# A change to a kernel

A Trainium2 kernel in raw Bass. Each change is traced through the code before it is run; then its result is given, and at the end why.

## The inputs

From the reference program:

~~~python
D_MODEL = 1024
BATCH = 1
SEQ = 128
DEPTH = 2
DEC_BATCH = 1
DEC_SEQ = 512
PAST_LEN = 128
GRID_W = 64
HEAD_DIM = 64
FNET_GROUPS = 8
FNET_GROUP_DIM = 64
FNET_WIDTH = FNET_GROUPS * FNET_GROUP_DIM
CONV_WIDTH = 512
CONV_K = 31
ATTN_HEADS = 8
ATTN_KV_HEADS = 2
ATTN_GROUP = ATTN_HEADS // ATTN_KV_HEADS
ATTN_Q = ATTN_HEADS * HEAD_DIM
ATTN_KV = ATTN_KV_HEADS * HEAD_DIM
WIN_HEADS = 8
WIN_KV_HEADS = 2
WIN_GROUP = WIN_HEADS // WIN_KV_HEADS
WIN_Q = WIN_HEADS * HEAD_DIM
WIN_KV = WIN_KV_HEADS * HEAD_DIM
WINDOW = 128
Q_BLOCK = 128
ROPE_THETA = 10000.0
N_BRANCH = 4
IN_SIZES = (FNET_WIDTH, 2 * CONV_WIDTH, ATTN_Q, ATTN_KV, ATTN_KV, WIN_Q, WIN_KV, WIN_KV, N_BRANCH * D_MODEL)
IN_COLS = sum(IN_SIZES)
N_KEYS = 128
N_EXPERTS = N_KEYS * N_KEYS
PEER_HEADS = 8
PEER_QDIM = 256
PEER_HALF = PEER_QDIM // 2
PEER_TOPK = 16
PEER_CHUNK = 128
EPS = 1e-6
NEG_INF = -1e30
kernel_name = "hybrid_diffusion_prefix_peer_step"
~~~

The reference program's inputs, by name, type and shape:

~~~text
x_prompt: float32 [1, 128, 1024]
x_sample: float32 [1, 512, 1024]
cache_attn_k: float32 [1, 2, 128, 2, 64]
cache_attn_v: float32 [1, 2, 128, 2, 64]
cache_win_k: float32 [1, 2, 128, 2, 64]
cache_win_v: float32 [1, 2, 128, 2, 64]
c: float32 [1, 1024]
c_ctx: float32 [1024]
norm1_g: float32 [2, 1024]
norm2_g: float32 [2, 1024]
w_ada: float32 [2, 1024, 6144]
b_ada: float32 [2, 6144]
w_in: float32 [2, 1024, 7168]
b_gate: float32 [2, 4, 1024]
w_fourier_out: float32 [2, 512, 1024]
conv_dw: float32 [2, 31, 512]
conv_b: float32 [2, 512]
conv_ln_g: float32 [2, 512]
conv_ln_b: float32 [2, 512]
w_conv_out: float32 [2, 512, 1024]
q_norm_g: float32 [2, 64]
k_norm_g: float32 [2, 64]
w_attn_out: float32 [2, 512, 1024]
win_sink: float32 [2, 8]
w_win_out: float32 [2, 512, 1024]
w_out: float32 [2, 1024, 1024]
w_peer_q: float32 [2, 1024, 2048]
peer_subkeys: float32 [2, 2, 128, 128]
peer_u: float32 [2, 16384, 1024]
peer_v: float32 [2, 16384, 1024]
final_norm_g: float32 [1024]
~~~

## The kernel

This version passes the check below. Parts that the changes do not touch are left out, as marked.

~~~python
from contextlib import ExitStack
import numpy as np
import concourse.bass as bass
from concourse import mybir
F32 = mybir.dt.float32
I32 = mybir.dt.int32
U32 = mybir.dt.uint32
ALU = mybir.AluOpType
ACT = mybir.ActivationFunctionType
AX = mybir.AxisListType
P = 128
D = 1024
DEPTH = 2
KD = D // P
TILES = 5
TOK = TILES * P
LAT = TOK - P
HALF = TOK // 2
HEADS, KVH, HD = 8, 2, 64
GROUP = HEADS // KVH
UNITS = 2 * HEADS
TAPS = 31
PAD = TAPS // 2
CONV = 512
CJ = CONV // P
SPAN = P + 2 * PAD + LAT
CPAD = SPAN + 2 * PAD
EXPERTS = 16384
PH = 8
TOPK = 16
SLOTS = PH * TOPK
EPS = 1e-6
SCALE = HD ** -0.5
NEG = -1e30 / SCALE
N_MOD, N_CP, N_QP, N_MG, N_OP, N_PQ = 24, 4, 8, 32, 4, 8
AT_CP = N_MOD
AT_QP = AT_CP + N_CP
AT_MG = AT_QP + N_QP
AT_OP = AT_MG + N_MG
AT_PQ = AT_OP + N_OP
LOADS = AT_PQ + N_PQ
WS = 4
SLOT_W = 2048
ROW = 2 * D
RING = 10
NG = 4
GROUPS = SLOTS // NG
N_GROUPS = TILES * GROUPS
PE_G = NG - 1
DIAGS = 2 * PE_G
PP = {}
_o = 0
for _n, _w in (("n1", KD), ("n2", KD), ("bada", 48), ("bg", 32), ("cw", CJ * TAPS), ("cb", CJ), ("lg", CJ), ("lb", CJ)):
    PP[_n] = (_o, _w)
    _o += _w
PPW = _o
class Sig:
    def __init__(self, sem, per, first):
        self.sem, self.per, self.first = sem, per, first
    def at(self, layer, n):
        return layer * self.per + (n + self.first)
class Small:
    def __init__(self, a):
        self.hs = a[:, 0:256]
        self.cand = a[:, 256:512]
        self.EQ = a[:, 512:1024].rearrange("p (c k a) -> p c k a", c=2, k=TOPK)
        self.sv = a[:, 1024:1056].rearrange("p (c k) -> p c k", c=2)
        self.si = a[:, 1056:1088].bitcast(U32).rearrange("p (c k) -> p c k", c=2)
# ... lines 69 to 75 left out
SMALL = 1264
def program(nc, ws, cst, tabs, masks, ppd, cvec, rowd, fing, skd, kcd, vcd, tables, xin,
            y_out, nk_out):
    with ExitStack() as ctx:
        def sb(name, shape, dt=F32):
            return ctx.enter_context(nc.sbuf_tensor(name, shape, dt))
        def sig(name, per=1, first=0):
            return Sig(ctx.enter_context(nc.semaphore(name)), per, first)
        x = sb("x", [P, TILES, D])
        hT = sb("hT", [P, KD, TOK])
        A = sb("A", [P, 2560 + 1792 + 6400])
        Fin = A[:, 0:2560].rearrange("p (t n) -> p t n", t=TILES)
        V = A[:, 2560:4352].rearrange("p (b n) -> p b n", b=7)
        TM = A[:, 4352:10752].rearrange("p (t n) -> p t n", t=TILES)
        SC = A[:, 0:10240].rearrange("p (t h k) -> p t h k", t=TILES, h=UNITS)
        M = sb("M", [P, TILES * D])
        convh = M[:, 0:CJ * CPAD].rearrange("p (j n) -> p j n", j=CJ)
        SQ = M[:, 0:CJ * SPAN].rearrange("p (j n) -> p j n", j=CJ)
        G = M[:, 2880:4160].rearrange("p (c n) -> p c n", c=2)
        RSTD = M[:, 4192:4192 + SPAN]
        Pb = [M[:, i * 640:(i + 1) * 640] for i in range(2)]
        PT = [M[:, 1280 + i * 640:1280 + (i + 1) * 640] for i in range(2)]
        MK = M[:, 2560:3584]
        QO = M[:, 3584:4608]
        mT = M[:, :].rearrange("p (k n) -> p k n", k=KD)
        h2 = M[:, :].rearrange("p (t n) -> p t n", t=TILES)
        B = sb("B", [P, 10240 + WS * SLOT_W])
        BR = B[:, 0:10240].rearrange("p (b j n) -> p b j n", b=4, j=CJ)
        YC = B[:, 5120:5120 + CJ * SPAN].rearrange("p (j n) -> p j n", j=CJ)
        Wt = [B[:, 10240 + s * SLOT_W:10240 + (s + 1) * SLOT_W] for s in range(WS)]
        XS = [B[:, 0:1024], B[:, 1024:2048]]
        JX = B[:, 3584:4608]
        AR = B[:, 0:6 * 256]
        QS = [B[:, 2048 + i * 640:2048 + (i + 1) * 640] for i in range(2)]
        R = sb("R", [P, 5376])
        ring = [B[:, i * ROW:(i + 1) * ROW] for i in range(RING - 1)] + [R[:, 0:ROW]]
        CS = R[:, 0:4096].rearrange("p (c t n) -> p c t n", c=2, t=4)
        C1, S1 = R[:, 4096:4224], R[:, 4224:4352]
        qT = R[0:64, 0:2048].rearrange("p (u n) -> p u n", u=UNITS)
        kTa = R[0:64, 2048:3584].rearrange("p (v n) -> p v n", v=KVH)
        kTw = R[0:64, 3584:5376].rearrange("p (v n) -> p v n", v=KVH)
        nrm = [R[:, 4400 + i * 50:4450 + i * 50] for i in range(3)]
        grow = R[:, 0:4096].rearrange("p (v s n) -> p v s n", v=2, s=2)
        EI = R[:, 4096:4096 + TILES * SLOTS].bitcast(I32)
        GT = R[:, 4736:4736 + TILES * SLOTS]
        T = sb("T", [P, 640])
        QN = [T[:, 0:512], M[:, 4608:5120]]
        SG = [TM[:, 0, 0:640], TM[:, 0, 640:1280]]
        PR = TM[:, 1, 0:640]
        hf = hT[:, :, :].rearrange("p k n -> p (k n)")
        acc = [hf[:, 0:1024], hf[:, 1024:2048]]
        early, steady = Small(R[:, 0:SMALL]), Small(hf[:, 2048:2048 + SMALL])
        diag = [hf[:, 3840 + i * P:3840 + (i + 1) * P] for i in range(DIAGS)]
        dots, gel = T[:, 0:2 * SLOTS], T[:, 2 * SLOTS:4 * SLOTS]
        cs = sb("cs", [P, 4, P])
        ident, onesD, BC, BSn = [cs[:, i, :] for i in range(4)]
# ... lines 132 to 137 left out
        skT = sb("skT", [P, 2, P])
        wgt = skT[:, :, :].rearrange("p c n -> p (c n)")
        adaT = sb("adaT", [P, 48, 2])
        aff = sb("aff", [P, 2, 4, KD])
        s1 = sb("s1", [P, 4 * TILES])
        sm = sb("sm", [P, 8, 2])
        ps = ctx.enter_context(nc.psum_tensor("ps", [P, 8, 512], F32))
# ... lines 145 to 196 left out
        ot_ev = sig("ot_ev", TILES, 1)
        rw_dg = sig("rw_dg", 8)
        rw_ps = sig("rw_ps", 8)
        rw_ev = sig("rw_ev", 8, 2)
        mg_g = sig("mg_g", N_MG)
        mg_sg = sig("mg_sg", N_MG)
        mg_ev = sig("mg_ev", N_MG, 2)
        mg_m = sig("mg_m", KD)
        op_ps = sig("op_ps", TILES - 1)
        op_x = sig("op_x", TILES)
        h2_ps = sig("h2_ps", TILES)
        h2_ev = sig("h2_ev", TILES)
        sk_in = sig("sk_in", 16)
        pq_ps = sig("pq_ps", UNITS // 2)
        pq_q = sig("pq_q", UNITS)
        pq_sp = sig("pq_sp", UNITS)
        pq_s = sig("pq_s", UNITS, 2)
        ei_ok = sig("ei_ok", TILES * PH)
        got = [sig(f"got{b}", 16 * N_GROUPS * NG // RING) for b in range(RING)]
        g_exp = sig("g_exp", TILES)
        u_done = sig("u_done", N_GROUPS)
        u_act = sig("u_act", N_GROUPS)
        wgt_ok = sig("wgt_ok", N_GROUPS)
        diag_ok = sig("diag_ok", N_GROUPS * PE_G)
        dve_used = sig("dve_used", N_GROUPS)
        pe_used = sig("pe_used", N_GROUPS * PE_G, DIAGS)
        tile_done = sig("tile_done", TILES)
        early_ok = sig("early_ok", 1)
        nk_done = sig("nk_done", 16 * 4)
        f_g = sig("f_g")
        f_ss = sig("f_ss")
        f_sq = sig("f_sq")
        f_y = sig("f_y")
        out_done = sig("out_done")
        block = ctx.enter_context(nc.Block())
        @block.sync
        def _(sp):
            for dst, src in ((x[:, :, :], xin.rearrange("(t p) n -> p t n", p=P)),
                             (cs[:, :, :], cst[:, 0:512].rearrange("p (c n) -> p c n", c=4)),
                             (rope[:, :, :, :], cst[:, 512:1024].rearrange("p (c t n) -> p c t n", c=2, t=4)),
                             (io[:, :], cst[:, 1024:1024 + 2 * TOPK + DEPTH]),
                             (pp[:, :, :], ppd.rearrange("p (l n) -> p l n", l=DEPTH)),
                             (cT[:, :, 0:2], cvec.rearrange("p (k s) -> p k s", k=KD)),
                             (row[:, :, :], rowd.partition_broadcast(P))):
                sp.dma_start(dst, src).then_inc(cst_in.sem, 16)
            for l in range(0, DEPTH):
                sp.wait_ge(layer_done.sem, layer_done.at(l, 0))
                sp.dma_start(R[:, 0:4352], tabs[:, :]).then_inc(tab_in.sem, 16)
                sp.dma_start(skT[:, :, :], skd[bass.ds(l * P, P), :].rearrange("p (c n) -> p c n", c=2))\
                    .then_inc(sk_in.sem, 16)
                def load(n, s, width):
                    sp.wait_ge(w_used.sem, w_used.at(l, n + 1 - WS))
                    sp.dma_start(Wt[s][:, 0:width], ws[bass.ds((l * LOADS + n) * P, P), 0:width])\
                        .then_inc(w_in[s].sem, 16)
                for q in range(0, AT_MG // WS):
                    for s in range(WS):
                        load(q * WS + s, s, SLOT_W)
                sp.wait_ge(fo_ops.sem, fo_ops.at(l, CJ))
                sp.wait_ge(ln_o.sem, ln_o.at(l, 1))
                sp.dma_start(MK, masks[:, :]).then_inc(kv_in.sem, 16)
                sp.dma_start(kTa[:, :, 4 * P:5 * P], kcd[bass.ds(l * 2 * HD, HD), :]
                             .rearrange("p (v n) -> p v n", v=KVH)).then_inc(kv_in.sem, 16)
                sp.dma_start(kTw[:, :, 6 * P:7 * P], kcd[bass.ds(l * 2 * HD + HD, HD), :]
                             .rearrange("p (v n) -> p v n", v=KVH)).then_inc(kv_in.sem, 16)
                sp.dma_start(V[:, 6, :], vcd[bass.ds(l * P, P), :]).then_inc(kv_in.sem, 16)
                sp.wait_ge(kq_ok.sem, kq_ok.at(l, 1))
                for i, src in enumerate((TM[:, 0, 512:640], V[:, 0, 0:128], TM[:, 0, 1152:1280], V[:, 0, 128:256])):
                    sp.dma_start(nk_out[bass.ds((l + i * DEPTH) * P, P), :], src).then_inc(nk_done.sem, 16)
                for q in range(AT_MG // WS, AT_OP // WS):
                    for s in range(WS):
                        load(q * WS + s, s, 12 * P)
                for q in range(AT_OP // WS, LOADS // WS):
                    for s in range(WS):
                        load(q * WS + s, s, SLOT_W)
            sp.wait_ge(layer_done.sem, DEPTH + 1)
            sp.dma_start(R[:, 0:D], fing.partition_broadcast(P)).then_inc(f_g.sem, 16)
            sp.wait_ge(f_y.sem, TILES)
            sp.dma_start(y_out.rearrange("(t p) n -> p t n", p=P), h2).then_inc(out_done.sem, 16)
            sp.wait_ge(out_done.sem, 16)
            sp.wait_ge(nk_done.sem, 64 * DEPTH)
        @block.gpsimd
        def _(pool):
            for l in range(0, DEPTH):
                pool.wait_ge(layer_done.sem, layer_done.at(l, 0))
                pool.memset(convh, 0.0)
                pool.memset(V[:, 5, :], 0.0).then_inc(pads.sem, 1)
                pool.wait_ge(fo_ops.sem, fo_ops.at(l, CJ))
                pool.memset(kTw[:, :, 5 * P:6 * P], 0.0).then_inc(pads.sem, 1)
                def queries(n):
                    flat = A[:, 4352:10752]
                    pool.tensor_copy(QN[0], flat[:, bass.ds(n * 1280 + 640, 512)])
                    pool.tensor_copy(QN[1], flat[:, bass.ds(n * 1280, 512)]).then_inc(qs_ok.sem, 1)
                pool.wait_ge(kq_ok.sem, kq_ok.at(l, 1))
                pool.wait_ge(ln_n.sem, ln_n.at(l, 1))
                queries(0)
                for n in range(1, TILES):
                    pool.wait_ge(qt_ps.sem, qt_ps.at(l, n))
                    queries(n)
                pool.wait_ge(pq_s.sem, pq_s.at(l, UNITS))
                for n in range(N_GROUPS * NG):
                    if n % TOPK == 0:
                        pool.wait_ge(ei_ok.sem, ei_ok.at(l, n // TOPK + 1))
                    if n >= RING:
                        g, i = divmod(n - RING, NG)
                        if i == 0:
                            pool.wait_ge(dve_used.sem, dve_used.at(l, g + 1))
                        else:
                            pool.wait_ge(pe_used.sem, pe_used.at(l, g * PE_G + i))
                    if n == RING - 1:
                        pool.wait_ge(early_ok.sem, early_ok.at(l, 1))
                    pool.indirect_dma_start(
                        out=ring[n % RING], out_offset=None, in_=tables[:, :],
                        in_offset=bass.IndirectOffsetOnAxis(ap=EI[:, n:n + 1], axis=0),
                    ).then_inc(got[n % RING].sem, 16)
        @block.tensor
        def _(pe):
            def arrived(l, n, s):
                pe.wait_ge(w_in[s].sem, w_in[s].at(l, (n + 1) * 16))
            def norm_transposes(l, first):
                for t in range(TILES):
                    bk = 4 + (t % 2) * 2
                    pe.wait_ge(n_xs.sem, n_xs.at(l, first + t + 1))
                    if t >= 2:
                        pe.wait_ge(n_ht.sem, n_ht.at(l, first + t - 1))
                    for k in range(KD):
                        last = pe.transpose(ps[:, bk + k // 4, (k % 4) * P:(k % 4 + 1) * P], XS[t % 2][:, k * P:(k + 1) * P], ident)
                    last.then_inc(n_tp.sem, 1)
            pe.sem_inc(w_used.sem, WS)
            pe.wait_ge(silu_c.sem, 1)
            pe.wait_ge(c_pad.sem, 1)
            psm = ps[:, :, :].rearrange("p b n -> p (b n)")
            for l in range(0, DEPTH):
# ... lines 329 to 358 left out
                for q in range(0, N_QP // WS):
                    for s in range(WS):
                        arrived(l, q + AT_QP // WS, s)
                        for t in range(TILES):
                            g = s * TILES + t
                            pe.wait_ge(qp_ev.sem, qp_ev.at(l, q * WS * TILES + g + 1 - 4))
                            for k in range(KD):
                                last = pe.matmul(ps[:, g % 4, 0:256], hT[:, k, t * P:(t + 1) * P],
                                                 Wt[s][:, k * 256:(k + 1) * 256], start=(k == 0), stop=(k == KD - 1))
                            last.then_inc(qp_ps.sem if t < TILES - 1 else w_used.sem, 1)
                pe.wait_ge(qp_ev.sem, qp_ev.at(l, N_QP * TILES))
                pe.wait_ge(tab_in.sem, tab_in.at(l, 16))
                h = SPAN // 2
                def channel_means(src, bank0):
                    for bank in range(2):
                        for j in range(CJ):
                            last = pe.matmul(ps[:, bank0 + bank, 0:h], onesD, src[:, j, bank * h:(bank + 1) * h],
                                             start=(j == 0), stop=(j == CJ - 1))
                    return last
                pe.wait_ge(cv_y.sem, cv_y.at(l, 1))
                channel_means(YC, 2).then_inc(ln_mp.sem, 1)
# ... lines 380 to 404 left out
                def attention(n, t):
# ... lines 406 to 430 left out
                    def transpose_part(u, i):
                        split = dve_blocks(t, u)
                        bank, o = (4, i) if i < split else (5, i - split)
                        return pe.transpose(ps[:, bank, o * P:(o + 1) * P], Pb[u % 2][:, i * P:(i + 1) * P], ident)
                    def value_part(u, i):
                        c = (u % HEADS) // GROUP * HD + windowed(u) * P
                        if t is None:
                            values = V[:, 0, c:c + HD]
                        elif not windowed(u):
                            values = V[:, (1, 2, 3, 4, 6)[i], c:c + HD]
                        elif i < 3:
                            values = A[:, 2560:4352][:, bass.ds((t + i) * 256 + c, HD)]
                        else:
                            values = V[:, 6, c:c + HD]
                        return pe.matmul(ps[:, 6 + u % 2, 0:HD], PT[u % 2][:, i * P:(i + 1) * P], values,
                                         start=(i == 0), stop=(i == blocks(t, u) - 1))
                    def transposes_and_values(u):
# ... lines 448 to 452 left out
                        pe.wait_ge(a_pd.sem, a_pd.at(l, u0 + u))
                        if nt and u < 2:
                            pe.wait_ge(ot_ev.sem, ot_ev.at(l, n))
                        if nv:
# ... lines 457 to 474 left out
                    last.then_inc(ot_ps.sem, 1)
                attention(0, None)
                pe.wait_ge(kv_in.sem, kv_in.at(l, 64))
                pe.wait_ge(pads.sem, pads.at(l, 2))
# ... lines 479 to 528 left out
                for q in range(0, N_PQ // WS):
                    def key_scores(i):
                        hp = q * 8 + i
                        pe.wait_ge(pq_q.sem, pq_q.at(l, hp + 1))
                        pe.wait_ge(pq_s.sem, pq_s.at(l, hp - 1))
                        for t in range(TILES):
                            last = pe.matmul(ps[:, (i % 2) * 2 + t // 4, (t % 4) * P:(t % 4 + 1) * P],
                                             QS[i % 2][:, t * P:(t + 1) * P], skT[:, i % 2, :], start=True, stop=True)
                        last.then_inc(pq_sp.sem, 1)
                    for i in range(8):
                        s = i // 2
                        if i % 2 == 0:
                            arrived(l, q + AT_PQ // WS, s)
                        for b in range(2):
                            for k in range(KD):
                                c = k * 256 + (i % 2) * P
                                last = pe.matmul(ps[:, 4 + (i % 2) * 2 + b, 0:HALF], Wt[s][:, c:c + P],
                                                 hT[:, k, b * HALF:(b + 1) * HALF], start=(k == 0), stop=(k == KD - 1))
                        last.then_inc(w_used.sem if i % 2 else pq_ps.sem, 1)
                        if i:
                            key_scores(i - 1)
                    key_scores(7)
                for g in range(N_GROUPS):
                    t, gt = divmod(g, GROUPS)
                    bk = 4 + (t % 2) * 2
                    if gt == 0 and t >= 2:
                        pe.wait_ge(tile_done.sem, tile_done.at(l, t - 1))
                    for i in range(1, NG):
                        p = g * PE_G + i - 1
                        v_row = ring[(g * NG + i) % RING][:, D:ROW]
                        pe.wait_ge(diag_ok.sem, diag_ok.at(l, p + 1))
                        for c in range(2):
                            mm = pe.matmul(ps[:, bk + c, :], diag[p % DIAGS], v_row[:, c * 512:(c + 1) * 512],
                                           start=(gt == 0 and i == 1), stop=(gt == GROUPS - 1 and i == NG - 1))
                        mm.then_inc(pe_used.sem, 1)
        @block.scalar
        def _(act):
            def norm(l, first, kind):
                n = first // TILES + 1
                act.wait_ge(n_ssq.sem, n_ssq.at(l, n))
                act.activation(s1[:, TILES:2 * TILES], s1[:, 0:TILES], ACT.Sqrt).then_inc(n_sq.sem, 1)
                for t in range(TILES):
                    bk = 4 + (t % 2) * 2
                    act.wait_ge(n_tp.sem, n_tp.at(l, first + t + 1))
                    for k in range(KD):
                        last = act.activation(hT[:, k, t * P:(t + 1) * P], ps[:, bk + k // 4, (k % 4) * P:(k % 4 + 1) * P],
                                              ACT.Identity, bias=aff[:, min(t, 1), 2 * kind + 1, k:k + 1],
                                              scale=aff[:, min(t, 1), 2 * kind, k:k + 1])
                    last.then_inc(n_ht.sem, 1)
            act.sem_inc(qp_ev.sem, 4)
            act.sem_inc(fo_g.sem, 1)
            act.sem_inc(fo_o.sem, 1)
# ... lines 581 to 586 left out
            for l in range(0, DEPTH):
                ppl = pp[:, :, :].rearrange("p l n -> p (l n)")
                def par(name, i):
                    return ppl[:, bass.ds(l * PPW + (PP[name][0] + i), 1)]
                act.wait_ge(aff_ok.sem, aff_ok.at(l, 1))
                norm(l, 0, 0)
# ... lines 593 to 599 left out
                for c in range(N_QP):
                    for t in range(TILES):
                        g = c * TILES + t
                        if t < TILES - 1:
                            act.wait_ge(qp_ps.sem, qp_ps.at(l, c * (TILES - 1) + t + 1))
                        else:
                            act.wait_ge(w_used.sem, w_used.at(l, AT_QP + c + 1))
                        src = ps[:, g % 4, 0:256]
# ... lines 608 to 613 left out
                        elif c == 5:
                            last = act.copy(V[:, t, :], src)
                        else:
                            last = act.copy(Fin[:, t, (c - 6) * 256:(c - 5) * 256], src)
                        last.then_inc(qp_ev.sem, 1)
# ... lines 619 to 646 left out
                for t in range(TILES):
                    blk = 5 if t == 0 else t - 1
                    act.copy(kTa[:, :, blk * P:(blk + 1) * P], ps[0:HD, t, 0:256].rearrange("p (v n) -> p v n", v=2))
                    last = act.copy(kTw[:, :, t * P:(t + 1) * P], ps[0:HD, t, 256:512].rearrange("p (v n) -> p v n", v=2))
                last.then_inc(kt_ev.sem, 1)
                def attention(n, t):
# ... lines 653 to 655 left out
                    def exps(u):
# ... lines 657 to 661 left out
                        if nb == 5:
                            src = ps[:, bk:bk + 2, 0:HALF]
                            dst = Pb[e].rearrange("p (i n) -> p i n", i=2)
                        else:
                            src, dst = ps[:, bk, 0:nb * P], Pb[e][:, 0:nb * P]
                        if windowed(u):
# ... lines 668 to 670 left out
                    def pt_copy(u):
                        nb, split = blocks(t, u), dve_blocks(t, u)
                        if nb == split:
                            act.sem_inc(a_pa.sem, 1)
                            return
                        act.wait_ge(a_t.sem, a_t.at(l, u0 + u + 1))
                        if u >= 2:
                            act.wait_ge(a_o.sem, a_o.at(l, u0 + u - 1))
                        act.copy(PT[u % 2][:, split * P:nb * P], ps[:, 5, 0:(nb - split) * P]).then_inc(a_pa.sem, 1)
# ... lines 680 to 687 left out
                    act.copy(brf[:, 0:4, bass.ds(n * P, P)], ps[:, 5, :].rearrange("p (j n) -> p j n", n=P))\
                        .then_inc(ot_ev.sem, 1)
                attention(0, None)
                for t in range(0, TILES - 1):
                    attention(t + 1, t)
# ... lines 693 to 708 left out
                for q in range(0, UNITS // 2):
                    for i in range(2):
                        if i == 0:
                            act.wait_ge(pq_ps.sem, pq_ps.at(l, q + 1))
                        else:
                            act.wait_ge(w_used.sem, w_used.at(l, q + (AT_PQ + 1)))
                        act.wait_ge(pq_s.sem, pq_s.at(l, q * 2 + i - 1))
                        act.copy(QS[i].rearrange("p (b n) -> p b n", b=2), ps[:, 4 + 2 * i:6 + 2 * i, 0:HALF])\
                            .then_inc(pq_q.sem, 1)
                for g in range(N_GROUPS):
                    t, gt = divmod(g, GROUPS)
                    if gt == 0:
                        act.wait_ge(ei_ok.sem, ei_ok.at(l, (t + 1) * PH))
                        gates = GT[:, t * SLOTS:(t + 1) * SLOTS]
                        act.activation(gates, gates, ACT.Exp).then_inc(g_exp.sem, 1)
                    c = g * NG % (2 * SLOTS)
                    act.wait_ge(u_done.sem, u_done.at(l, g + 1))
                    act.activation(gel[:, c:c + NG], dots[:, c:c + NG], ACT.Gelu_apprx_tanh).then_inc(u_act.sem, 1)
                    act.wait_ge(wgt_ok.sem, wgt_ok.at(l, g + 1))
                    for i in range(1, NG):
                        p = g * PE_G + i - 1
                        act.wait_ge(pe_used.sem, pe_used.at(l, p + 1 - DIAGS))
                        act.activation(diag[p % DIAGS], ident, ACT.Copy, scale=wgt[:, c + i:c + i + 1]).then_inc(diag_ok.sem, 1)
            act.wait_ge(f_ss.sem, 1)
            act.activation(s1[:, TILES:2 * TILES], s1[:, 0:TILES], ACT.Sqrt).then_inc(f_sq.sem, 1)
        @block.vector
        def _(v):
            def square_sum(t):
                return v.scalar_tensor_tensor(out=JX, in0=x[:, t, :], scalar=1.0, in1=x[:, t, :], op0=ALU.mult, op1=ALU.mult,
                                              accum_out=s1[:, 2 * TILES + t:2 * TILES + t + 1])
            def inverse_roots(ssq, sq, at_sq):
                v.drain()
                v.tensor_scalar(out=s1[:, 0:TILES], in0=s1[:, 2 * TILES:3 * TILES], scalar1=1.0 / D, scalar2=EPS,
                                op0=ALU.mult, op1=ALU.add).then_inc(ssq.sem, 1)
                v.wait_ge(sq.sem, at_sq)
                v.reciprocal(s1[:, 3 * TILES:4 * TILES], s1[:, TILES:2 * TILES])
                v.drain()
            def norm(l, first):
                inverse_roots(n_ssq, n_sq, n_sq.at(l, first // TILES + 1))
                for t in range(TILES):
                    if t >= 2:
                        v.wait_ge(n_tp.sem, n_tp.at(l, first + t - 1))
                    v.tensor_scalar(out=XS[t % 2], in0=x[:, t, :], scalar1=s1[:, 3 * TILES + t:3 * TILES + t + 1], scalar2=None,
                                    op0=ALU.mult).then_inc(n_xs.sem, 1)
            xf = x[:, :, :].rearrange("p t n -> p (t n)")
# ... lines 754 to 758 left out
            v.sem_inc(pq_s.sem, 2)
            v.sem_inc(pe_used.sem, DIAGS)
            v.wait_ge(cst_in.sem, 7 * 16)
            v.sem_inc(layer_done.sem, 1)
            for l in range(0, DEPTH):
                ppl = pp[:, :, :].rearrange("p l n -> p (l n)")
                rowl = row[:, :, :].rearrange("p l n -> p (l n)")
                def par(name, i=0, n=1):
                    return ppl[:, bass.ds(l * PPW + (PP[name][0] + i), n)]
                def rowp(o, n):
                    return rowl[:, bass.ds(l * (2 * HD + HEADS) + o, n)]
                v.wait_ge(w_used.sem, w_used.at(l, N_MOD))
                v.tensor_copy(AR.rearrange("p (b n) -> p b n", b=3), ps[:, 0:3, :]).then_inc(mod_ev.sem, 1)
# ... lines 772 to 774 left out
                for m in range(2 * N_MOD // WS):
                    src = ps[:, 4 + m // 4, (m % 4) * P:(m % 4 + 1) * P].rearrange("p (s c) -> p s c", s=WS)[:, :, 0:2]
                    v.tensor_tensor(out=ad5[:, m // 2, m % 2], in0=src,
                                    in1=bada[:, m // 2, m % 2].unsqueeze(2).broadcast_to([P, WS, 2]), op=ALU.add)
                v.drain()
                for kind in range(2):
                    gain = par(("n1", "n2")[kind], 0, KD)
                    for s in range(2):
                        v.scalar_tensor_tensor(out=aff[:, s, 2 * kind, :], in0=adaT[:, (1 + 3 * kind) * KD:(2 + 3 * kind) * KD, s],
                                               scalar=1.0, in1=gain, op0=ALU.add, op1=ALU.mult)
                        v.tensor_copy(aff[:, s, 2 * kind + 1, :], adaT[:, 3 * kind * KD:(3 * kind + 1) * KD, s])
                v.tensor_scalar(out=nsink[:, :], in0=rowp(2 * HD, HEADS), scalar1=-1.0, scalar2=None, op0=ALU.mult)\
                    .then_inc(aff_ok.sem, 1)
                for t in range(TILES):
# ... lines 789 to 799 left out
                for j in range(CJ):
                    v.tensor_scalar(out=YC[:, j, :], in0=convh[:, j, 0:SPAN], scalar1=par("cw", j * TAPS),
                                    scalar2=par("cb", j), op0=ALU.mult, op1=ALU.add)
                chf = M[:, 0:CJ * CPAD]
                for k in range(1, TAPS):
                    v.drain()
                    for j in range(CJ):
                        v.scalar_tensor_tensor(out=YC[:, j, :], in0=chf[:, bass.ds(k + j * CPAD, SPAN)],
                                               scalar=ppl[:, bass.ds(l * PPW + k + (PP["cw"][0] + j * TAPS), 1)],
                                               in1=YC[:, j, :], op0=ALU.mult, op1=ALU.add)
                v.drain().then_inc(cv_y.sem, 1)
                v.wait_ge(qp_ev.sem, qp_ev.at(l, 5 * TILES))
                tmf = A[:, 4352:10752]
                NH = HEADS + KVH
                def heads_of(t, lo=0, hi=NH):
                    return tmf[:, bass.ds(t * 1280 + lo * HD, (hi - lo) * HD)].rearrange("p (h d) -> p h d", d=HD)
                for t in range(TILES):
                    sq = T[:, :].rearrange("p (h d) -> p h d", d=HD)
                    v.tensor_tensor(out=sq, in0=heads_of(t), in1=heads_of(t), op=ALU.mult)
                    v.drain()
                    v.tensor_reduce(out=nrm[2][:, t * NH:(t + 1) * NH], in_=sq, axis=AX.X, op=ALU.add)
                    v.drain()
                v.tensor_scalar(out=nrm[0], in0=nrm[2], scalar1=1.0 / HD, scalar2=EPS, op0=ALU.mult, op1=ALU.add)\
                    .then_inc(kq_s.sem, 1)
                v.wait_ge(kq_r.sem, kq_r.at(l, 1))
# ... lines 825 to 858 left out
                v.tensor_scalar(out=RSTD.rearrange("p (b n) -> p b n", b=2), in0=ps[:, 2:4, 0:h], scalar1=EPS, scalar2=None,
                                op0=ALU.add).then_inc(ln_v.sem, 1)
                v.wait_ge(ln_sr.sem, ln_sr.at(l, 1))
                v.reciprocal(RSTD, RSTD)
# ... lines 863 to 866 left out
                def attention(n, t):
# ... lines 868 to 900 left out
                    def out(u):
                        v.wait_ge(a_o.sem, a_o.at(l, u0 + u + 1))
                        v.tensor_scalar(out=QO[:, u * HD:(u + 1) * HD], in0=ps[:, 6 + u % 2, 0:HD],
                                        scalar1=sm[:, 4, u % 2:u % 2 + 1], scalar2=None, op0=ALU.mult).then_inc(a_on.sem, 1)
                    for u in range(UNITS + 2):
                        if u < UNITS:
# ... lines 907 to 925 left out
                for j in range(0, KD):
                    for b in range(4):
# ... lines 928 to 930 left out
                        dst = mf[:, bass.ds(j * TOK, TOK)]
                        to = dst if b == 0 else PR
                        v.tensor_tensor(out=to.rearrange("p (b n) -> p b n", b=2), in0=ps[:, bk:bk + 2, 0:HALF],
                                        in1=SG[b % 2].rearrange("p (b n) -> p b n", b=2), op=ALU.mult).then_inc(mg_ev.sem, 1)
                        v.drain()
                        if b:
                            v.tensor_tensor(out=dst, in0=dst, in1=PR, op=ALU.add)
                            last = v.drain()
                    last.then_inc(mg_m.sem, 1)
                for t in range(TILES):
                    bk = (t % 4) * 2
                    if t < TILES - 1:
                        v.wait_ge(op_ps.sem, op_ps.at(l, t + 1))
                    else:
                        v.wait_ge(w_used.sem, w_used.at(l, AT_PQ))
                    v.tensor_tensor(out=JX.rearrange("p (b n) -> p b n", b=2), in0=ps[:, bk:bk + 2, :],
                                    in1=grow[:, 0, min(t, 1), :].rearrange("p (b n) -> p b n", b=2), op=ALU.mult).then_inc(op_x.sem, 1)
                    v.drain()
                    v.tensor_tensor(out=x[:, t, :], in0=x[:, t, :], in1=JX, op=ALU.add)
                    v.drain()
                    square_sum(t)
# ... lines 952 to 970 left out
                def half_tops(w, t, h):
                    v.tensor_copy(w.hs, A[:, bass.ds(t * (UNITS * P) + h * (2 * P), 2 * P)])
                    v.drain()
                    top16([w.hs[:, 0:P], w.hs[:, P:2 * P]], [w.sv[:, c, :] for c in range(2)], [w.si[:, c, :] for c in range(2)])
                def pair_tops(w, t, h):
                    v.tensor_copy(w.sf, w.si)
                    v.tensor_tensor(out=w.cand.rearrange("p (a b) -> p a b", a=TOPK),
                                    in0=w.sv[:, 0, :].unsqueeze(2).broadcast_to([P, TOPK, TOPK]),
                                    in1=w.sv[:, 1, :].unsqueeze(1).broadcast_to([P, TOPK, TOPK]), op=ALU.add)
                    v.drain()
                    top16([w.cand], [w.tv], [w.ti])
                full = [P, 2, TOPK, TOPK]
                def places(w, t, h):
                    v.tensor_scalar(out=GT[:, bass.ds(t * SLOTS + h * TOPK, TOPK)], in0=w.tv, scalar1=w.tv[:, 0:1], scalar2=None,
                                    op0=ALU.subtract)
                    v.tensor_scalar(out=w.pu[:, 0, :], in0=w.ti, scalar1=TOPK * (TOPK - 1), scalar2=None, op0=ALU.bitwise_and)
                    v.tensor_scalar(out=w.pu[:, 1, :], in0=w.ti, scalar1=TOPK - 1, scalar2=None, op0=ALU.bitwise_and)
                    v.drain()
                    v.tensor_copy(w.pf, w.pu)
                    v.drain()
                    v.tensor_tensor(out=w.EQ, in0=w.pf.unsqueeze(3).broadcast_to(full),
                                    in1=io[:, 0:2 * TOPK].rearrange("p (c a) -> p c a", c=2).unsqueeze(2).broadcast_to(full),
                                    op=ALU.is_equal)
                    v.drain()
                def numbers(w, t, h):
                    v.tensor_tensor(out=w.EQ, in0=w.EQ, in1=w.sf.unsqueeze(2).broadcast_to(full), op=ALU.mult)
                    v.drain()
                    v.tensor_reduce(out=w.ef, in_=w.EQ, axis=AX.X, op=ALU.add)
                    v.drain()
                    v.scalar_tensor_tensor(out=w.er, in0=w.ef[:, 0, :], scalar=float(P), in1=w.ef[:, 1, :], op0=ALU.mult, op1=ALU.add)
                    v.drain()
                    v.tensor_scalar(out=EI[:, bass.ds(t * SLOTS + h * TOPK, TOPK)], in0=w.er,
                                    scalar1=io[:, bass.ds(l + 2 * TOPK, 1)], scalar2=None, op0=ALU.add)
                    v.drain().then_inc(ei_ok.sem, 1)
                parts = (half_tops, pair_tops, places, numbers)
                v.wait_ge(nk_done.sem, nk_done.at(l, 64))
                scf = A[:, 0:10240].rearrange("p (t n) -> p t n", t=TILES)
                for h in range(0, PH):
                    for i in range(2):
                        hp = h * 2 + i
                        v.wait_ge(pq_sp.sem, pq_sp.at(l, hp + 1))
                        v.tensor_copy(scf[:, 0:4, bass.ds(hp * P, P)], ps[:, 2 * i, :].rearrange("p (t n) -> p t n", n=P))
                        v.tensor_copy(scf[:, 4, bass.ds(hp * P, P)], ps[:, 2 * i + 1, 0:P]).then_inc(pq_s.sem, 1)
                    v.drain()
                    for part in parts:
                        part(early, 0, h)
                v.drain().then_inc(early_ok.sem, 1)
                def group_products(g):
                    for n in range(g * NG, (g + 1) * NG):
                        u_row = ring[n % RING][:, 0:D]
                        v.wait_ge(got[n % RING].sem, got[n % RING].at(l, (n // RING + 1) * 16))
                        v.scalar_tensor_tensor(out=u_row, in0=u_row, scalar=1.0, in1=h2[:, n // SLOTS, :], op0=ALU.mult,
                                               op1=ALU.mult, accum_out=dots[:, n % (2 * SLOTS):n % (2 * SLOTS) + 1])
                    v.drain().then_inc(u_done.sem, 1)
                def gates(t):
                    v.wait_ge(g_exp.sem, g_exp.at(l, t + 1))
                    e3 = GT[:, t * SLOTS:(t + 1) * SLOTS].rearrange("p (h k) -> p h k", h=PH)
                    v.tensor_reduce(out=s1[:, 0:8], in_=e3, axis=AX.X, op=ALU.add)
                    v.drain()
                    v.reciprocal(s1[:, 8:16], s1[:, 0:8])
                    v.drain()
                    v.tensor_tensor(out=e3, in0=e3, in1=s1[:, 8:16].unsqueeze(2).broadcast_to([P, PH, TOPK]), op=ALU.mult)
                    v.drain()
                def weights(g):
                    c = g * NG % (2 * SLOTS)
                    v.wait_ge(u_act.sem, u_act.at(l, g + 1))
                    v.tensor_tensor(out=wgt[:, c:c + NG], in0=gel[:, c:c + NG], in1=GT[:, g * NG:(g + 1) * NG], op=ALU.mult)
                    v.drain().then_inc(wgt_ok.sem, 1)
                def group_sums(g):
                    c = g * NG % (2 * SLOTS)
                    a, v_row = acc[g // GROUPS % 2], ring[g * NG % RING][:, D:ROW]
                    if g % GROUPS == 0:
                        last = v.tensor_scalar(out=a, in0=v_row, scalar1=wgt[:, c:c + 1], scalar2=None, op0=ALU.mult)
                    else:
                        v.wait_ge(dve_used.sem, dve_used.at(l, g))
                        last = v.scalar_tensor_tensor(out=a, in0=v_row, scalar=wgt[:, c:c + 1], in1=a, op0=ALU.mult, op1=ALU.add)
                    last.then_inc(dve_used.sem, 1)
                def residual(t, s):
                    a = acc[t % 2]
                    v.drain()
                    v.wait_ge(pe_used.sem, pe_used.at(l, (t + 1) * GROUPS * PE_G))
                    a2 = a.rearrange("p (b n) -> p b n", b=2)
                    v.tensor_tensor(out=a2, in0=a2, in1=ps[:, 4 + (t % 2) * 2:6 + (t % 2) * 2, :], op=ALU.add)
                    v.drain()
                    v.tensor_tensor(out=a, in0=a, in1=grow[:, 1, s, :], op=ALU.mult)
                    v.drain()
                    xt = x[:, t, :]
                    v.tensor_tensor(out=xt, in0=xt, in1=a, op=ALU.add)
                    v.drain().then_inc(tile_done.sem, 1)
                for g in range(N_GROUPS):
                    t, gt = divmod(g, GROUPS)
                    group_products(g)
                    if g:
                        group_sums(g - 1)
                    if gt == 0:
                        gates(t)
                    weights(g)
                    if gt == 1 and t:
                        residual(t - 1, min(t - 1, 1))
                    if t + 1 < TILES:
                        parts[gt % NG](steady, t + 1, gt // NG)
                group_sums(N_GROUPS - 1)
                residual(TILES - 1, 1)
                v.drain().then_inc(layer_done.sem, 1)
# ... lines 1075 to 1082 left out
def windowed(u):
    return u < HEADS
def blocks(t, u):
    return 1 if t is None else 4 if windowed(u) else 5
def dve_blocks(t, u):
    return (blocks(t, u) + 1) // 2
def shape_constants():
    f8 = np.float64
    eye = np.eye(P, dtype=np.float32)
    ones = np.full((P, P), 1.0 / CONV, np.float32)
    def dft(n):
        a = 2 * np.pi * ((np.arange(n)[:, None] * np.arange(n)[None, :]) % n).astype(f8) / n
        return np.cos(a) / np.sqrt(n), np.sin(a) / np.sqrt(n)
    c64, s64 = dft(HD)
    z = np.zeros((HD, HD))
# ... lines 1098 to 1101 left out
    pos = np.arange(LAT)
    ang = np.concatenate([(pos // 64).astype(np.float32)[:, None] * inv, (pos % 64).astype(np.float32)[:, None] * inv], -1)
    c, s = np.cos(ang), np.sin(ang)
    cc, ss = np.concatenate([c, c], -1), np.concatenate([-s, s], -1)
# ... lines 1106 to 1110 left out
    tab = tab.astype(np.float32)
    q, k = np.arange(P)[:, None], np.arange(P)[None, :]
    lo, up, no = np.where(k >= q, 0, NEG), np.where(k <= q, 0, NEG), np.full((P, P), NEG)
    mask = np.concatenate([m for t in range(4) for m in (no if t == 0 else lo, no if t == 3 else up)], 1).astype(np.float32)
    return cst, tab, mask
def kernel(**inp):
    import concourse.bacc as bacc
    from concourse.bass_utils import run_bass_kernel_spmd as run
    g = {k: np.asarray(v) for k, v in inp.items()}
    def cols(w, width=256):
        d, k, n = w.shape
        return w.reshape(d, k // P, P, n // width, width).transpose(0, 3, 2, 1, 4).reshape(d, n // width, P, -1)
    w_in = g["w_in"]
    f, c_a, c_g, aq, ak, av, wq, wk, wv, gl = np.split(
# ... lines 1125 to 1134 left out
    def pt(a):
        return a.reshape(DEPTH, -1, P).transpose(2, 0, 1)
    cw = g["conv_dw"].reshape(DEPTH, TAPS, CJ, P).transpose(3, 0, 2, 1).reshape(P, DEPTH, -1)
    ppd = np.concatenate([pt(g["norm1_g"]), pt(g["norm2_g"]), pt(g["b_ada"]), pt(g["b_gate"].reshape(DEPTH, -1)), cw,
# ... lines 1139 to 1145 left out
    cst, tab, mask = shape_constants()
    tables = np.concatenate([g["peer_u"], g["peer_v"]], 2).reshape(-1, ROW)
    arrays = dict(ws=ws, cst=cst, tabs=tab, masks=mask, ppd=ppd, cvec=cvec, rowd=rowd, fing=g["final_norm_g"], skd=skd,
                  kcd=kcd, vcd=vcd, tables=tables, xin=xin)
    arrays = {k: np.ascontiguousarray(a) for k, a in arrays.items()}
    nc = bacc.Bacc("TRN2", target_bir_lowering=False, num_devices=1)
    args = [nc.dram_tensor(k, a.shape, F32, kind="ExternalInput").ap() for k, a in arrays.items()]
    y = nc.dram_tensor("y", (TOK, D), F32, kind="ExternalOutput").ap()
    nk = nc.dram_tensor("nk", (4 * DEPTH * P, P), F32, kind="ExternalOutput").ap()
# ... lines 1155 to 1159 left out
~~~

## The check

Each version is built for the chip and then run in the instruction-level simulator with its race detector on. The run must end, and the outputs must be finite and agree with the reference within bounds. A version can fail by a data race, a semaphore race, a deadlock, NaN or inf, wrong values, a read of memory that it has not written, or a refusal by the build. The simulator fills memory that was never written with NaN and refuses most reads of bytes that still belong to an earlier tile. The race detector takes semaphore waits and drains, with what follows from them, as order. Queue order serves between TensorE's matmuls and transposes, except in the row-tile case below; on another engine it does not order a compute instruction's write after an earlier compute instruction's read, whatever the distance. It also counts as data races, when nothing orders them, two engines on one PSUM bank and 32-partition quadrant, reads included; two matmuls from different row tiles of one tiling mode into one bank and quadrant; and two Pool instructions in which different Q7 cores both read or both write the same 16 partitions, the cores being counted from each operand's start partition. A wait on an engine's compute instruction covers its earlier compute instructions. Most reads of SBUF or PSUM bytes last written under another tensor's name are refused, padding included.

## Change 1, to the kernel above

~~~diff
--- before.py
+++ after.py
@@ -46,8 +46,24 @@
 NG = 4
 GROUPS = SLOTS // NG
 N_GROUPS = TILES * GROUPS
-PE_G = NG - 1
-DIAGS = 2 * PE_G
+PE_G = 2
+DVE_G = NG - PE_G
+DIAGS = 6
+def rows_in_ring():
+    homes, before, free, last = [], [], list(range(RING)), {}
+    for n in range(N_GROUPS * NG):
+        if n % SLOTS == 6 * NG:
+            free.insert(0, RING + n // SLOTS)
+        s = free.pop(0)
+        homes.append(s)
+        before.append(last.get(s))
+        last[s] = n
+        free.append(s)
+    return homes, before
+HOME, BEFORE = rows_in_ring()
+HOMES = RING + TILES
+TURN = [HOME[:n].count(HOME[n]) for n in range(N_GROUPS * NG)]
+TURNS = [HOME.count(s) for s in range(HOMES)]
 PP = {}
 _o = 0
 for _n, _w in (("n1", KD), ("n2", KD), ("bada", 48), ("bg", 32), ("cw", CJ * TAPS), ("cb", CJ), ("lg", CJ), ("lb", CJ)):
@@ -108,7 +124,8 @@
         AR = B[:, 0:6 * 256]
         QS = [B[:, 2048 + i * 640:2048 + (i + 1) * 640] for i in range(2)]
         R = sb("R", [P, 5376])
-        ring = [B[:, i * ROW:(i + 1) * ROW] for i in range(RING - 1)] + [R[:, 0:ROW]]
+        ring = [B[:, i * ROW:(i + 1) * ROW] for i in range(RING - 1)] + [R[:, 0:ROW]] \
+            + [A[:, t * ROW:(t + 1) * ROW] for t in range(TILES)]
         CS = R[:, 0:4096].rearrange("p (c t n) -> p c t n", c=2, t=4)
         C1, S1 = R[:, 4096:4224], R[:, 4224:4352]
         qT = R[0:64, 0:2048].rearrange("p (u n) -> p u n", u=UNITS)
@@ -212,13 +229,13 @@
         pq_sp = sig("pq_sp", UNITS)
         pq_s = sig("pq_s", UNITS, 2)
         ei_ok = sig("ei_ok", TILES * PH)
-        got = [sig(f"got{b}", 16 * N_GROUPS * NG // RING) for b in range(RING)]
+        got = [sig(f"got{b}", 16 * TURNS[b]) for b in range(HOMES)]
         g_exp = sig("g_exp", TILES)
         u_done = sig("u_done", N_GROUPS)
         u_act = sig("u_act", N_GROUPS)
         wgt_ok = sig("wgt_ok", N_GROUPS)
         diag_ok = sig("diag_ok", N_GROUPS * PE_G)
-        dve_used = sig("dve_used", N_GROUPS)
+        dve_used = sig("dve_used", N_GROUPS * DVE_G)
         pe_used = sig("pe_used", N_GROUPS * PE_G, DIAGS)
         tile_done = sig("tile_done", TILES)
         early_ok = sig("early_ok", 1)
@@ -296,18 +313,20 @@
                 for n in range(N_GROUPS * NG):
                     if n % TOPK == 0:
                         pool.wait_ge(ei_ok.sem, ei_ok.at(l, n // TOPK + 1))
-                    if n >= RING:
-                        g, i = divmod(n - RING, NG)
-                        if i == 0:
-                            pool.wait_ge(dve_used.sem, dve_used.at(l, g + 1))
+                    if BEFORE[n] is not None:
+                        g, i = divmod(BEFORE[n], NG)
+                        if i < PE_G:
+                            pool.wait_ge(pe_used.sem, pe_used.at(l, g * PE_G + i + 1))
                         else:
-                            pool.wait_ge(pe_used.sem, pe_used.at(l, g * PE_G + i))
-                    if n == RING - 1:
+                            pool.wait_ge(dve_used.sem, dve_used.at(l, g * DVE_G + i - PE_G + 1))
+                    if HOME[n] == RING - 1 and BEFORE[n] is None:
                         pool.wait_ge(early_ok.sem, early_ok.at(l, 1))
+                    if HOME[n] >= RING and BEFORE[n] is None:
+                        pool.wait_ge(ei_ok.sem, ei_ok.at(l, (HOME[n] - RING + 1) * PH))
                     pool.indirect_dma_start(
-                        out=ring[n % RING], out_offset=None, in_=tables[:, :],
+                        out=ring[HOME[n]], out_offset=None, in_=tables[:, :],
                         in_offset=bass.IndirectOffsetOnAxis(ap=EI[:, n:n + 1], axis=0),
-                    ).then_inc(got[n % RING].sem, 16)
+                    ).then_inc(got[HOME[n]].sem, 16)
         @block.tensor
         def _(pe):
             def arrived(l, n, s):
@@ -553,13 +572,13 @@
                     bk = 4 + (t % 2) * 2
                     if gt == 0 and t >= 2:
                         pe.wait_ge(tile_done.sem, tile_done.at(l, t - 1))
-                    for i in range(1, NG):
-                        p = g * PE_G + i - 1
-                        v_row = ring[(g * NG + i) % RING][:, D:ROW]
+                    for i in range(PE_G):
+                        p = g * PE_G + i
+                        v_row = ring[HOME[g * NG + i]][:, D:ROW]
                         pe.wait_ge(diag_ok.sem, diag_ok.at(l, p + 1))
                         for c in range(2):
                             mm = pe.matmul(ps[:, bk + c, :], diag[p % DIAGS], v_row[:, c * 512:(c + 1) * 512],
-                                           start=(gt == 0 and i == 1), stop=(gt == GROUPS - 1 and i == NG - 1))
+                                           start=(gt == 0 and i == 0), stop=(gt == GROUPS - 1 and i == PE_G - 1))
                         mm.then_inc(pe_used.sem, 1)
         @block.scalar
         def _(act):
@@ -725,8 +744,8 @@
                     act.wait_ge(u_done.sem, u_done.at(l, g + 1))
                     act.activation(gel[:, c:c + NG], dots[:, c:c + NG], ACT.Gelu_apprx_tanh).then_inc(u_act.sem, 1)
                     act.wait_ge(wgt_ok.sem, wgt_ok.at(l, g + 1))
-                    for i in range(1, NG):
-                        p = g * PE_G + i - 1
+                    for i in range(PE_G):
+                        p = g * PE_G + i
                         act.wait_ge(pe_used.sem, pe_used.at(l, p + 1 - DIAGS))
                         act.activation(diag[p % DIAGS], ident, ACT.Copy, scale=wgt[:, c + i:c + i + 1]).then_inc(diag_ok.sem, 1)
             act.wait_ge(f_ss.sem, 1)
@@ -1017,8 +1036,8 @@
                 v.drain().then_inc(early_ok.sem, 1)
                 def group_products(g):
                     for n in range(g * NG, (g + 1) * NG):
-                        u_row = ring[n % RING][:, 0:D]
-                        v.wait_ge(got[n % RING].sem, got[n % RING].at(l, (n // RING + 1) * 16))
+                        u_row = ring[HOME[n]][:, 0:D]
+                        v.wait_ge(got[HOME[n]].sem, got[HOME[n]].at(l, (TURN[n] + 1) * 16))
                         v.scalar_tensor_tensor(out=u_row, in0=u_row, scalar=1.0, in1=h2[:, n // SLOTS, :], op0=ALU.mult,
                                                op1=ALU.mult, accum_out=dots[:, n % (2 * SLOTS):n % (2 * SLOTS) + 1])
                     v.drain().then_inc(u_done.sem, 1)
@@ -1038,13 +1057,15 @@
                     v.drain().then_inc(wgt_ok.sem, 1)
                 def group_sums(g):
                     c = g * NG % (2 * SLOTS)
-                    a, v_row = acc[g // GROUPS % 2], ring[g * NG % RING][:, D:ROW]
-                    if g % GROUPS == 0:
-                        last = v.tensor_scalar(out=a, in0=v_row, scalar1=wgt[:, c:c + 1], scalar2=None, op0=ALU.mult)
-                    else:
-                        v.wait_ge(dve_used.sem, dve_used.at(l, g))
-                        last = v.scalar_tensor_tensor(out=a, in0=v_row, scalar=wgt[:, c:c + 1], in1=a, op0=ALU.mult, op1=ALU.add)
-                    last.then_inc(dve_used.sem, 1)
+                    a = acc[g // GROUPS % 2]
+                    for i in range(DVE_G):
+                        v_row, w = ring[HOME[g * NG + PE_G + i]][:, D:ROW], wgt[:, c + PE_G + i:c + PE_G + i + 1]
+                        if g % GROUPS == 0 and i == 0:
+                            last = v.tensor_scalar(out=a, in0=v_row, scalar1=w, scalar2=None, op0=ALU.mult)
+                        else:
+                            v.wait_ge(dve_used.sem, dve_used.at(l, g * DVE_G + i))
+                            last = v.scalar_tensor_tensor(out=a, in0=v_row, scalar=w, in1=a, op0=ALU.mult, op1=ALU.add)
+                        last.then_inc(dve_used.sem, 1)
                 def residual(t, s):
                     a = acc[t % 2]
                     v.drain()
~~~

### Trace

1. The hunks in order.
 - Constants: `PE_G` 3→2, new `DVE_G` = 2, `DIAGS` stays 6. `rows_in_ring()` builds `HOME`, `BEFORE`; `TURN`, `TURNS`, `HOMES` = 15 follow.
 - `ring` gains five views `A[:, t * ROW:(t + 1) * ROW]`, over the scores SC.
 - `got` has 15 semaphores with `per` = 16·TURNS[b]; `dve_used` has `per` 320; `pe_used` falls to 320.
 - Pool: a refill waits on `BEFORE[n]`; first use of homes 9 and 10..14 has its own wait.
 - PE: rows i = 0, 1 of a group into banks 4..7, indices p = 2g+i.
 - ACT: diags for i = 0, 1.
 - DVE `group_products`: the row is `ring[HOME[n]]`, `got` counted by `TURN`.
 - DVE `group_sums`: rows i = 2, 3 into `acc`, waiting and incrementing per row.

2. The schedule by hand. `free` starts as 0..9. Rows 0..9 take homes 0..9 with BEFORE None; rows 10..23 take n%10 with BEFORE = n−10. At n = 24, `n % SLOTS == 6 * NG` holds, so home 10 goes to the front, is popped, and is appended. Row 25 pops the home of row 14 (distance 11), and row 35 pops home 10 (BEFORE 24). Home 11 enters at 152, 12 at 280, 13 at 408, 14 at 536. The distance becomes 12, 13, 14, 15. BEFORE[n] never decreases among rows that have one. The names used (N_GROUPS, SLOTS, RING, NG) are all defined above the function.

3. Are the five new homes in bounds and in the right scores? A has 10752 columns; home 14 ends at 10240. `SC = A[:, 0:10240]` has 16·128 = 2048 columns a tile, equal to ROW = 2048. So home 10+t is exactly tile t's scores, as `half_tops` reads them: `A[:, bass.ds(t * (UNITS * P) + h * (2 * P), 2 * P)]`.

4. Can a gather overwrite scores still to be read? Home 10+t is first used at n = 128t+24, behind `ei_ok.at(l, (HOME[n] - RING + 1) * PH)`, which is 8(t+1). Increment 8(t+1) comes from `numbers` for tile t, h = 7, on `v.drain().then_inc(ei_ok.sem, 1)`. That drain follows all eight `half_tops` of tile t; later stages read `w.sv` and other Small fields, not A. The score copies into `scf` are all issued before head 7 of tile 0 finishes in the early loop, so the write-after-write is covered as well. At t = 1, steady `half_tops` reads columns 2048..4095 in groups 0..31; home 11 is written after count 16. While tile 1's groups read tile 2's scores (4096..6143), only homes 10 and 11 of A are in play. The order is complete.

5. Other users of A before that point: the nk_out DMAs read TM and V, and `v.wait_ge(nk_done.sem, nk_done.at(l, 64))` precedes the `scf` copies. SG and PR lie in TM, but the merge ended before the scores. In the next layer, the pool memset of V waits on `layer_done`, and ACT's writes of Fin and V follow `aff_ok`, which DVE issues after its last `residual`. That residual waited for all `pe_used`, and DVE waited on every `got`. No engine holds an open access to A there. Everything stays under the tensor name "A".

6. Does the wait at a new home close a cycle? At n = 24 the pool needs count 8, produced in the early loop without any gathered row. At n = 152 it needs 16, produced at the end of DVE group 31, whose last row is 127, already issued. At n = 536 it needs 40, from group 127 (last row 511). Each wait is seven groups ahead of need. Home 9 keeps `early_ok` at n = 9, the same trip as the former `n == RING - 1`.

7. Does the refill itself close a cycle? DVE's rows of group g−1 are released only by `group_sums(g - 1)`, after `group_products(g)` needs rows up to 4g+3. At the smallest distance, 10, row 4g+3 needs row 4g−7 = 4(g−2)+1, a PE row of group g−2. Row 4g needs 4g−10 = 4(g−3)+2, a DVE row of group g−3, released after the products of g−2. For g = 5: row 20 needs row 10 (group 2, i = 2), summed in trip 3; row 23 needs row 13 (group 3, i = 1), whose matmul follows `weights(3)`. Both precede trip 5's products. Larger distances only loosen this.

8. Are the release counts exact? Row 13: g, i = 3, 1, `pe_used.at(l, 3*2+1+1)` = 8; the matmul with p = 7 is the eighth. Row 10: g, i = 2, 2, `dve_used.at(l, 2*2+2-2+1)` = 5; increments 1..4 come from groups 0 and 1, the fifth from group 2's row i = 2. In layer 1 both bases are 320, matching 160·2 increments each; `pe_used` also carries `first` = 6 against `v.sem_inc(pe_used.sem, DIAGS)`. A PE row's U half was read and rewritten by DVE before `u_done`, and `u_act`, `wgt_ok` and `diag_ok` lead from there to the matmul. A DVE row's products precede its sum on the same engine. So the DMA follows every access of the old row.

9. `got`: row 24 has TURN 0 and waits 16; row 35 has TURN 1 and waits 32. Row 35's gather is issued after row 24's release, which follows the wait for 16, so two gathers never share a semaphore in flight. The Trainium skill's DMA page wants the full 16 and warns of sharing between transfers in flight; that is met. Layer 1's base is 16·TURNS[b], exactly the increments of layer 0. The printed signals plus five more show no approach to the 256 on the core, of which some are reserved, though lines 145 to 196 are not printed.

10. `group_sums`: g = 0, i = 0 writes acc[0] with `tensor_scalar` and increments to 1. i = 1 waits `dve_used.at(l, 1)` and adds. g = 1 waits 2, then 3. g = 32, i = 0 starts acc[1]; its increment is number 65, and i = 1 waits for 65. g = 159, i = 1 waits 319 and makes 320. Each read of the accumulator follows the completion of its last write. acc[0] at g = 64 was last read by `residual(0)`, which drained. The weight slice at c = 252, i = 1 is 255:256, inside 256 columns; `weights(g)` drained before it is read. `residual` opens with a drain, covering the last sum.

11. PE: start is at gt = 0, i = 0 in both banks, stop at gt = 31, i = 1. For each bank, start is on the first matmul of the tile, which the PSUM page of the Trainium skill requires of an accumulation group. Tile 2 reuses banks 4 and 5 behind `tile_done.at(l, 1)`. `residual` waits (t+1)·64 matmuls; the four PSUM-using parties are otherwise unchanged. ACT at p = 6 rewrites diag[0] after waiting for one matmul: `pe_used.at(l, 1)`. Diag 5 ends at 3840+768 = 4608, inside the 5120 columns of `hf`.

12. Values: each group still sums all four rows once, two on PE and two on DVE, with the weight columns c+0, c+1 and c+2, c+3 against rows at matching i. The order of fp32 addition changes, and rows i = 0, 2 and 3 change engine. New operands are fp32 SBUF views over 128 partitions from partition 0, legal for VectorE and TensorE. `top16` is left out, but its printed arguments are Small fields only.

13. No fault was found. The riskiest new access is the gather into A over scores; `pool.wait_ge(ei_ok.sem, ei_ok.at(l, (HOME[n] - RING + 1) * PH))` closes it. The forecast is that the version passes; the remaining doubt lies in lines not printed.

Verdict before the run: it passes the check (chance of passing: 91 in 100).

### Result

The version passed the check. It also gave the right result on a Trainium2 chip.

## Why change 1 passed

A near version failed with a data race:

~~~text
RaceCondition: Single-core race (core 0)
WRITE(A) without proper synchronization with prior op READ(A) which is DVE instruction #2747, but this WRITE is only synchronized with DVE instructions through #2746. The current op is SDMA packets on SWDGE queue 0 (qPoolDynamic) engines 0,1,2,3,4,5,6,7,8,9,10,11,12,13,14,15 (#512 on engine 0).
Prior Instruction I-24616 : DVE TensorCopy out=[dt.float32@hT_set+2048:[[5120, 128], [1, 256]]] in=[dt.float32@A_set+9984:[[10752, 128], [1, 256]]] 
[cut]
~~~

From that version to this one:

~~~diff
--- before.py
+++ after.py
@@ -53,5 +53,5 @@
     homes, before, free, last = [], [], list(range(RING)), {}
     for n in range(N_GROUPS * NG):
-        if n % SLOTS == 0:
+        if n % SLOTS == 6 * NG:
             free.insert(0, RING + n // SLOTS)
         s = free.pop(0)
@@ -320,6 +320,8 @@
                         else:
                             pool.wait_ge(dve_used.sem, dve_used.at(l, g * DVE_G + i - PE_G + 1))
-                    if HOME[n] == RING - 1 and BEFORE[n] is None or n == 0:
+                    if HOME[n] == RING - 1 and BEFORE[n] is None:
                         pool.wait_ge(early_ok.sem, early_ok.at(l, 1))
+                    if HOME[n] >= RING and BEFORE[n] is None:
+                        pool.wait_ge(ei_ok.sem, ei_ok.at(l, (HOME[n] - RING + 1) * PH))
                     pool.indirect_dma_start(
                         out=ring[HOME[n]], out_offset=None, in_=tables[:, :],
~~~

The riskiest place is the gather into home 10+t, which overwrites exactly tile t's scores. `pool.wait_ge(ei_ok.sem, ei_ok.at(l, (HOME[n] - RING + 1) * PH))` holds it until all eight heads of that tile are numbered, so every `half_tops` read has finished.

The near version brought home 14 in at n = 512, and its only `ei_ok` wait was 512//16+1 = 33: tile 4, head 0. The message names the read at A+9984 = 4·2048 + 7·256, 256 wide, which is head 7 of tile 4. Gather order gave more, but stopped short of head 7's read. Row 511 reused the home of row 497 = 4·124+1, a PE row that depends on `weights(124)`, and trip 124 issues that `half_tops` just after it. This fits "only synchronized with DVE instructions through #2746", one short of #2747. By the same count, rows 127, 255 and 383 wait on releases that come after head 7 of the tile whose scores the next row overwrites.

In this version n = 536 waits for 40. Row 535 also reuses row 521 (group 130), so the later entry would order the read too; each edit alone is not run. The message and the code's counts decide this: the detector takes semaphore waits and drains as order.

The trace in hindsight. The forecast was right. Step 4 decided it: count 8(t+1) follows the drain after the tile's last `half_tops`; step 13 rightly names that wait as what closes the riskiest access.

Step 11 is false in two counts. "waits (t+1)·64 matmuls" is 64(t+1) increments, each after two matmuls, so 128(t+1) matmuls; "one matmul" for diag[0] is likewise one increment, two matmuls. "the four PSUM-using parties" are three engines, by the PSUM page. Step 8 has the same slip in "the matmul with p = 7 is the eighth": p = 7 is the eighth increment, after the fifteenth and sixteenth matmuls of that loop. None of these touches the order.

The semaphore total in step 9 and `top16` in step 12 rested on left-out lines; the build and run settle both.

To carry over. When a gather buffer is laid over data another engine still reads piecewise, check that the wait before its first use covers the last piece, not just the piece whose indices the gather needs, and recount the reuse distance for each new buffer.
